# A change to a kernel

A Trainium2 kernel in Tile. Each change is traced through the code before it is run; then its result is given, and at the end why.

## The inputs

From the reference program:

~~~python
D_MODEL = 1024
BATCH = 1
SEQ = 256
DEPTH = 2
HEAD_DIM = 64
D_MIX = D_MODEL
POOL_WIDTH = D_MIX // 4
POOL_WINDOWS = (2, 4, 8, 16)
POOL_GROUP = POOL_WIDTH // len(POOL_WINDOWS)
MOBA_WIDTH = D_MIX // 4
MOBA_HEADS = MOBA_WIDTH // HEAD_DIM
MOBA_BLOCK = 256
MOBA_TOPK = 3
MOBA_QCHUNK = 32
DIL_WIDTH = D_MIX // 4
DIL_HEADS = DIL_WIDTH // HEAD_DIM
DILATIONS = ((128, 1), (512, 4), (2048, 16))
CONV_WIDTH = D_MIX - POOL_WIDTH - MOBA_WIDTH - DIL_WIDTH
CONV_KERNEL = 31
ROPE_THETA = 500000.0
ROPE_DIMS = HEAD_DIM // 4
D_FF = 2816
RMS_EPS = 1e-6
LN_EPS = 1e-5
NEG_INF = -1e30
OFF_POOL = 0
OFF_MOBA = OFF_POOL + POOL_WIDTH
OFF_DIL = OFF_MOBA + 3 * MOBA_WIDTH
OFF_CONV = OFF_DIL + 3 * DIL_WIDTH
D_IN = OFF_CONV + 2 * CONV_WIDTH
GRID_W = 64
CTX_LEN = 256
EPS = 1e-6
NEG_INF_2 = -1e30
MIX_WIDTH = D_MODEL
A_GROUPS = 4
A_CHUNK = 128
A_WIDTH = MIX_WIDTH // 2
A_GDIM = A_WIDTH // A_GROUPS
B_HEADS = 8
B_WIDTH = MIX_WIDTH - A_WIDTH
B_HDIM = B_WIDTH // B_HEADS
def setup_inputs(seed=0):
    out = dict(first_inputs(seed))
    for name, value in second_inputs(seed + 1).items():
        if name != "x":
            out[name + "_2"] = value
    return out
def setup_inputs(seed=0):
    import zlib
    import numpy as np
    out = dict(_drawn_inputs(seed))
    spreads = {}
    factors = {'conv_b': 6.396,
     'conv_ln_b': 8.0,
     'a_b_s_2': 3.235,
     'a_v_g_2': 5.624,
     'b_rpb_2': 6.343,
     'c_q_g_2': 8.0,
     'c_k_g_2': 8.0,
     'conv_b_2': 5.417}
    for name, (base, spread) in spreads.items():
        noise = np.random.default_rng([zlib.crc32(name.encode()), seed]).standard_normal(out[name].shape)
        drawn = base * np.exp(spread * noise) if base else spread * noise
        out[name] = __import__('jax').numpy.asarray(drawn.astype(out[name].dtype))
    for name, factor in factors.items():
        out[name] = (out[name] * factor).astype(out[name].dtype)
    return out
~~~

## The kernel

This version passes the check below. Parts that the changes do not touch are left out, as marked.

~~~python
import math
from contextlib import ExitStack
import numpy as np
import concourse.bass as bass
import concourse.tile as tile
from concourse import mybir
F32 = mybir.dt.float32
F32R = mybir.dt.float32r
I32 = mybir.dt.int32
AF = mybir.ActivationFunctionType
ALU = mybir.AluOpType
AX = mybir.AxisListType
PSUM = bass.MemoryType.PSUM
NOSYNC = mybir.DependencyInfo(mybir.DependencyClass.NoSync, mybir.DependencyReason.DATA)
D, DFF, S = 1024, 2816, 256
KD, KF = D // 128, DFF // 128
NEG = -1e30
NPOOL, PRB = 8, 3
NMM, NSP, NPY = 2, 3, 1
NHOLD = 2
HK, KM = 1, 1
KN = 20
EM = 6
RA, RB = 0.45, 2.4
SCALE = 0.125
RSQRT = (0.27405939, -4.24202642, 5.26542766, -0.903489949, 1.70681203)
TWO_PI = 2.0 * math.pi
def _const_tables():
    col = {}
    parts = []
    def put(name, arr):
        arr = np.asarray(arr, np.float32).reshape(128, -1)
        o = sum(p.shape[1] for p in parts)
        col[name] = (o, o + arr.shape[1])
        parts.append(arr)
# ... lines 36 to 39 left out
    dm = np.where(cnt > 0, np.log(np.maximum(cnt, 1).astype(np.float64)), NEG)
    for name, m in (("causal", cm), ("dil", dm)):
        put(name, np.concatenate([m[:128, :128], m[128:, :256]], axis=1))
    wnd = np.array([[2, 4], [8, 16]])
# ... lines 44 to 55 left out
def _rpb_index():
    q, k = np.arange(256)[:, None], np.arange(256)[None, :]
    r, qc, kr, kc = q // 64, q % 64, k // 64, k % 64
    c0 = np.clip(qc - 8, 0, 48)
    inside = (kc >= c0) & (kc < c0 + 16)
    idx = (kr - r + 7) * 31 + (kc - qc + 15)
    return np.where(inside, idx, 15 * 31)
def _cols(v):
    v = np.asarray(v)
    return np.ascontiguousarray(v.reshape(-1, 128).T)
def _fm(w, n0, n1):
    w = np.asarray(w)[:, n0:n1]
    return w.reshape(-1, 128, (n1 - n0) // 256, 256).transpose(2, 1, 0, 3)
def _tm(w, n0, n1, width=512):
    w = np.asarray(w)[:, n0:n1]
    return w.reshape(-1, 128, (n1 - n0) // width, width).transpose(2, 1, 0, 3)
_QKV = ((256, 768), (1024, 1536), (768, 1024), (1536, 1792))
def _layout(inputs):
# ... lines 74 to 94 left out
    def put(name, arr):
        o = sum(p.shape[1] for p in parts)
        col[name] = (o, o + arr.shape[1])
        parts.append(arr)
    for n in ("ffn1_norm", "mix_norm", "ffn2_norm", "pool_scale", "conv_w", "conv_b", "conv_ln_g",
              "conv_ln_b", "a_v_g_2", "conv_w_2", "conv_b_2", "norm_g_2", "c_2", "c_ctx_2", "b_ada_2"):
        put(n, _cols(x[n]))
# ... lines 102 to 109 left out
_PLAIN = ["final_norm", "w_ada_2", "b_ada_2", "norm_g_2", "a_b_s_2", "c_q_g_2", "c_k_g_2"]
def build(tc, a, out, col, ccol, stop=99):
    nc = tc.nc
    V, A, P, T = nc.vector, nc.scalar, nc.gpsimd, nc.tensor
    with ExitStack() as ctx:
        _build(ctx, tc, nc, V, A, P, T, a, out, col, ccol, stop)
def _build(ctx, tc, nc, V, A, P, T, a, out, col, ccol, stop):
    def pool(name, bufs, space=None, stack=None, side=None):
        kw = dict(space=space) if space is not None else {}
        if side is not None:
            kw["side"] = side
        return (stack or ctx).enter_context(tc.tile_pool(name=name, bufs=bufs, reuse_waits="tile", **kw))
# ... lines 122 to 129 left out
    xs = res.tile([128, 2, D], F32, name="xs")
    xc = res.tile([128, 2, D], F32, name="xc")
    cst = const.tile([128, a["consts"].shape[1]], F32, name="cst")
    par = const.tile([128, a["params"].shape[1]], F32, name="par")
# ... lines 134 to 139 left out
    junk = res.tile([128, 512], F32, name="junk")
    xT = [res.tile([128, KD, 512], F32R, name=n) for n in ("xTh", "xTl")]
    def C(name):
        lo, hi = ccol[name]
        return cst[:, lo:hi]
    def pcol(name, i):
        lo, _ = col[name]
        return par[:, lo + i:lo + i + 1]
# ... lines 148 to 151 left out
    def load_w(src, split=2):
        srcs = src if isinstance(src, list) else [src]
        k, n = sum(x.shape[1] for x in srcs), srcs[0].shape[2]
        raw = wraw.tile([128, 2048], F32, name="raw")[:, :k * n].rearrange("p (k n) -> p k n", n=n)
        k0 = 0
        for x in srcs:
            nc.sync.dma_start(raw[:, k0:k0 + x.shape[1]], x)
            k0 += x.shape[1]
        hi = whi.tile([128, 2048], F32R, name="hi")[:, :k * n].rearrange("p (k n) -> p k n", n=n)
        lo = wlo.tile([128, 2048], F32R, name="lo")[:, :k * n].rearrange("p (k n) -> p k n", n=n)
        step = -(-k // split)
        behind = hold.pop(0) if hold else ()
        for k0 in range(0, k, step):
            s = slice(k0, min(k, k0 + step))
            f = A.activation(hi[:, s], raw[:, s], AF.Copy)
            e = V.tensor_tensor(lo[:, s], raw[:, s], hi[:, s].bitcast(F32), op=ALU.subtract)
            for x, y in zip((f, e), behind):
                after(x, y)
        last_lo[:] = [e]
        return hi, lo
    def mm3(ps, l, r, li, ri, start, stop):
        lh, ll = l[0][li], l[1][li]
        rh, rl = r[0][ri], r[1][ri]
        f = T.matmul(ps, lh, rh, start=start, stop=False, skip_group_check=True)
        T.matmul(ps, lh, rl, start=False, stop=False, skip_group_check=True)
        e = T.matmul(ps, ll, rh, start=False, stop=stop, skip_group_check=True)
        return f, e
    def after(first, last):
        tc.add_manual_dep(first.ins, last.ins.name, NOSYNC, reason="groups of one bank in turn")
    def split(hi, lo, src, scale=None):
        return (A.activation(hi, src, AF.Copy),
                V.tensor_tensor(lo, src, hi.bitcast(F32), op=ALU.subtract))
    def rsqrt(v, n, root=1.0):
        y, t, u, w = (small.tile([128, n], F32, name=f"rs{i}", tag=f"rs{i}_{n}") for i in range(4))
# ... lines 186 to 192 left out
        V.scalar_tensor_tensor(u, t, RSQRT[1], t, op0=ALU.add, op1=ALU.mult)
        V.scalar_tensor_tensor(w, t, RSQRT[3], t, op0=ALU.add, op1=ALU.mult)
        V.scalar_tensor_tensor(u, u, RSQRT[2], y, op0=ALU.add, op1=ALU.mult)
        last_rsqrt[:] = [V.scalar_tensor_tensor(w, w, RSQRT[4], u, op0=ALU.add, op1=ALU.mult)]
        return w
    def rstd(ssum, n, count, eps):
        v = small.tile([128, n], F32, name="rv", tag=f"rv{n}")
        V.tensor_scalar(v, ssum, count * eps, None, op0=ALU.add)
        return rsqrt(v, n, math.sqrt(count))
    def sumsq(tts):
        ss = small.tile([128, 4, 2], F32, name="ss")
        for tt in tts:
            for h in range(2):
                A.activation(junk, xs[:, tt, h * 512:(h + 1) * 512], AF.Square,
                             accum_out=ss[:, tt, h:h + 1])
        return ss
    def rms_cols(ss, t0, nt):
        v = small.tile([128, nt], F32, name="ssv", tag=f"ssv{nt}")
        V.scalar_tensor_tensor(v, ss[:, t0:t0 + nt, 0], D * 1e-6, ss[:, t0:t0 + nt, 1],
                               op0=ALU.add, op1=ALU.add)
        return rsqrt(v, nt, math.sqrt(D))
    class Norm1:
        def __init__(self, gname, l):
            self.gain, self.l = gname, l
            self.ss, self.done = None, 0
        def half(self):
            h, self.done = self.done, self.done + 1
            if h == 0:
                self.ss = small.tile([128, 2, 2], F32, name="ssp")
# ... lines 222 to 224 left out
            for k in range(4 * h, 4 * h + 4, 2):
                ps = tp.tile([128, 2, 256], F32, name="xtp", tag="tp")
# ... lines 227 to 230 left out
                for kk in range(2):
                    g = pcol(self.gain, self.l * KD + k + kk)
                    hi, lo = xT[0][:, k + kk, :256], xT[1][:, k + kk, :256]
                    A.activation(hi, ps[:, kk], AF.Copy, scale=g)
                    V.scalar_tensor_tensor(lo, ps[:, kk], g, hi.bitcast(F32),
                                           op0=ALU.mult, op1=ALU.subtract)
        def finish(self):
            while self.done < 2:
                self.half()
            r = rms_cols(self.ss, 0, 2)
            pr = tp.tile([128, 256], F32, name="prb", tag="tp")
            for tt in range(2):
                T.matmul(pr[:, tt * 128:(tt + 1) * 128], r[:, tt:tt + 1].to_broadcast([128, 128]), ident,
                         start=True, stop=True)
            rb = pn.tile([128, 256], F32, name="rb", tag="dg")
            A.activation(rb, pr, AF.Copy)
            return r, rb
    def fm_pair(mm, w, mcols, n, name):
        ps = mm.tile([128, 2, n], F32, name=name, tag="mm")
        last = None
        for j in range(2):
            for k in range(KD):
                f, e = mm3(ps[:, j], w, xT, (slice(None), k, slice(j * 128, (j + 1) * 128)),
                           (slice(None), k, slice(0, n)), k == 0, k == KD - 1)
                if k == 0 and last is not None:
                    after(f, last)
            last = e
        return ps
    def ffn1(norm, nxt, wg, wu, wd, l, after_mixer, nside=0, early=None, between=None):
        with ExitStack() as st:
            work = pool("fwork", 2, stack=st, side="right")
            hp = pool("fh", 1, stack=st, side="right")
            banks = [pool(n, b, PSUM, st) for n, b in (("fa", 2), ("fb", 4))]
# ... lines 264 to 266 left out
            rh = small.tile([128, 2], F32, name="rh")
            V.tensor_scalar(rh, r, 0.5, None, op0=ALU.mult)
            hT = [hp.tile([128, KF, 256], F32R, name=n) for n in ("hTh", "hTl")]
            for m in range(0, KF, 2):
# ... lines 271 to 276 left out
                g = work.tile([128, 2, 256], F32, name="g")
                V.tensor_tensor(g, pg, rb[:, None, :].to_broadcast([128, 2, 256]), op=ALU.mult)
                A.activation(g, g, AF.Silu)
                h = work.tile([128, 2, 256], F32, name="h")
# ... lines 281 to 285 left out
            for half in range(2):
                bank = banks[half == (nxt is None)]
                py = [bank.tile([128, 512], F32, name="py", tag="mm") for _ in range(2)]
# ... lines 289 to 303 left out
    def rope_tables():
        with ExitStack() as st:
            w = pool("rwork", 1, stack=st)
            pi = w.tile([128, 2], I32, name="pi")
            nc.sync.dma_start(pi, a["pos"])
            pf = w.tile([128, 2], F32, name="pf")
            V.tensor_copy(pf, pi)
            ang = w.tile([128, 2, 8], F32, name="ang")
            for tt in range(2):
                V.tensor_scalar(ang[:, tt], C("inv"), pf[:, tt:tt + 1], None, op0=ALU.mult)
            kk = w.tile([128, 2, 8], F32, name="kk")
            big = 12582912.0
            V.tensor_scalar(kk, ang, 1.0 / TWO_PI, big, op0=ALU.mult, op1=ALU.add)
            V.tensor_scalar(kk, kk, big, None, op0=ALU.subtract)
            rem, left = TWO_PI, []
            for bits in (6, 14, 22):
# ... lines 320 to 330 left out
    def bc_mid(ap, n):
        return ap[:, None, :].to_broadcast([128, n, ap.shape[-1]])
    def mixer1(norm, nxt, l):
        w_fm, w_tm, w_out = a["w_in_fm"][l], a["w_in_tm"][l], a["w_out"][l]
        with ExitStack() as st:
            work = pool("mwork", 2, stack=st)
            keep = pool("mkeep", 1, stack=st)
            ta = pool("mta", 2, PSUM, st)
            mm = pool("mmm", 4, PSUM, st)
# ... lines 340 to 346 left out
            ga = pn.tile([128, 2, 256], F32, name="ga", tag="xv", bufs=3)
            V.tensor_tensor(ga, pa, rb2, op=ALU.mult)
            gg = pn.tile([128, 2, 256], F32, name="gg", tag="xv", bufs=3)
            V.tensor_tensor(gg, pg, rb2, op=ALU.mult)
            A.activation(gg, gg, AF.Tanh, scale=0.5)
            hc = keep.tile([128, 2, 30 + 256], F32, name="hc")
            P.memset(hc[:, :, 0:30], 0.0)
            V.scalar_tensor_tensor(hc[:, :, 30:], gg, 1.0, ga, op0=ALU.add, op1=ALU.mult)
            qkv = keep.tile([128, 2, 1536], F32, name="qkv")
            def qkv_part(n):
                cw = [load_w(w_tm[n][:, k0:k0 + 4]) for k0 in (0, 4)]
                pq = [mm.tile([128, 512], F32, name="pq", tag="mm") for _ in range(2)]
                for k in range(KD):
                    for tt in range(2):
                        mm3(pq[tt], xT, cw[k // 4], (slice(None), k, slice(tt * 128, tt * 128 + 128)),
                            (slice(None), k % 4), k == 0, k == KD - 1)
                for tt in range(2):
                    A.activation(qkv[:, tt, n * 512:(n + 1) * 512], pq[tt], AF.Copy,
                                 scale=r[:, tt:tt + 1])
            def scores(qo, mask, name):
                v8 = qkv[:, :, qo:qo + 512].rearrange("p t (h d) -> p t h d", d=64)
                t1, t2 = v8[:, :, :, 0:8], v8[:, :, :, 8:16]
                cb, sb = (t[:, :, None, :].to_broadcast([128, 2, 8, 8]) for t in (cs, sn))
                rt = [work.tile([128, 2, 8, 8], F32, name=f"rt{i}", bufs=1) for i in range(4)]
                P.tensor_tensor(rt[0], t1, cb, op=ALU.mult)
                P.tensor_tensor(rt[1], t2, sb, op=ALU.mult)
                P.tensor_tensor(rt[2], t2, cb, op=ALU.mult)
                P.tensor_tensor(rt[3], t1, sb, op=ALU.mult)
                P.tensor_tensor(t1, rt[0], rt[1], op=ALU.subtract)
                P.tensor_tensor(t2, rt[2], rt[3], op=ALU.add)
                qkT = keep.tile([128, 4, 256], F32, name="qkT")
                for tt in range(2):
                    ps = tp.tile([128, 4, 128], F32, name="pqk", tag="tp")
                    for b in range(4):
                        T.transpose(ps[:, b], qkv[:, tt, qo + b * 128:qo + (b + 1) * 128], ident)
                    A.activation(qkT[:, :, tt * 128:(tt + 1) * 128], ps, AF.Copy)
                e0 = work.tile([128, 4, 128], F32, name="e0", bufs=1)
                e1 = work.tile([128, 4, 256], F32, name="e1", bufs=1)
                mx = small.tile([128, 8], F32, name="mx")
                den = small.tile([128, 8], F32, name="den")
                for qt in range(2):
                    nk = 128 + 128 * qt
                    pss = [ta.tile([128, 2, nk], F32, name="ps", tag="ta") for _ in range(2)]
                    for i in range(2):
                        for par in range(2):
                            hs = slice(64 * par, 64 * par + 64)
                            T.matmul(pss[par][:, i], qkT[hs, i, qt * 128:qt * 128 + 128], qkT[hs, 2 + i, 0:nk],
                                     start=True, stop=True)
                    mk = mask[:, 0:128] if qt == 0 else mask[:, 128:384]
                    for par in range(2):
                        e = (e0, e1)[qt][:, 2 * par:2 * par + 2]
                        c0 = 4 * qt + 2 * par
                        mc = slice(c0, c0 + 2)
                        V.scalar_tensor_tensor(e, pss[par], SCALE, bc_mid(mk, 2), op0=ALU.mult, op1=ALU.add)
                        V.reduce_max(mx[:, mc], e, axis=AX.X, negate=True)
                        for i in range(2):
                            A.activation(e[:, i], e[:, i], AF.Exp, bias=mx[:, c0 + i:c0 + i + 1],
                                         accum_out=den[:, c0 + i:c0 + i + 1])
                        V.reciprocal(den[:, mc], den[:, mc])
                        V.tensor_tensor(e, e, den[:, mc, None].to_broadcast([128, 2, nk]), op=ALU.mult)
                pt0 = keep.tile([128, 4, 256], F32, name=f"pt0{name}")
                pt1 = keep.tile([128, 4, 128], F32, name=f"pt1{name}")
                for src, ko, dst in ((e0, 0, pt0[:, :, 0:128]), (e1, 0, pt0[:, :, 128:256]), (e1, 128, pt1)):
                    ps = tp.tile([128, 4, 128], F32, name="ppt", tag="tp")
                    for h in range(4):
                        T.transpose(ps[:, h], src[:, h, ko:ko + 128], ident)
                    A.activation(dst, ps, AF.Copy)
                return pt0, pt1
            def values(pt, vo, m0):
                pt0, pt1 = pt
                for j in range(2):
                    ps = ta.tile([128, 256], F32, name="pyv", tag="ta")
                    for tt in range(2):
                        for s in range(2):
                            h, c = 2 * j + s, 2 * s + j
                            T.matmul(ps[64 * s:64 * s + 64, 128 * tt:256], qkv[:, tt, vo + h * 64:vo + h * 64 + 64],
                                     (pt0, pt1)[tt][:, c], start=tt == 0, stop=tt == 1, skip_group_check=True)
                    split(mixT[0][:, m0 + j], mixT[1][:, m0 + j], ps)
            def pool_mix(pp):
                up = keep.tile([128, 2, 16 + 256], F32, name="up")
                P.memset(up[:, :, 0:16], 0.0)
                V.tensor_tensor(up[:, :, 16:], pp, rb2, op=ALU.mult)
                s2 = work.tile([128, 2, 272], F32, name="s2", bufs=1)
                P.tensor_tensor(s2[:, :, 1:], up[:, :, 1:], up[:, :, :-1], op=ALU.add)
                s4 = work.tile([128, 2, 272], F32, name="s4", bufs=1)
                P.tensor_tensor(s4[:, :, 3:], s2[:, :, 3:], s2[:, :, 1:-2], op=ALU.add)
                s8 = work.tile([128, 272], F32, name="s8", bufs=1)
                P.tensor_tensor(s8[:, 7:], s4[:, 1, 7:], s4[:, 1, 3:-4], op=ALU.add)
                s16 = work.tile([128, 272], F32, name="s16", bufs=1)
                P.tensor_tensor(s16[:, 15:], s8[:, 15:], s8[:, 7:-8], op=ALU.add)
                sums = ((s2[0:64, 0], s4[64:128, 0]), (s8[0:64], s16[64:128]))
                pl = keep.tile([128, 2, 256], F32, name="pl")
                rw, rc = C("pool_rw"), C("pool_rc").rearrange("p (j t) -> p j t", j=2)
                for j in range(2):
                    for s in range(2):
                        hs = slice(64 * s, 64 * s + 64)
                        sv = sums[j][s]
                        e = work.tile([128, 16], F32, name="pe16")
                        P.tensor_tensor(e[hs], sv[:, 16:32], rc[hs, j], op=ALU.mult)
                        P.tensor_tensor(pl[hs, j, 0:16], e[hs], up[hs, j, 16:32], op=ALU.subtract)
                        V.scalar_tensor_tensor(pl[hs, j, 16:], sv[:, 32:], rw[hs, j:j + 1], up[hs, j, 32:],
                                               op0=ALU.mult, op1=ALU.subtract)
                for j in range(2):
                    ps = tp.tile([128, 256], F32, name="pps", tag="tp")
                    for s in range(2):
                        hs = slice(64 * s, 64 * s + 64)
                        T.matmul(ps[hs], poolw[hs, l, j, :], pl[hs, j, :], start=True, stop=True)
                    sc = pcol("pool_scale", l * 2 + j)
                    A.activation(mixT[0][:, j], ps, AF.Copy, scale=sc)
                    V.scalar_tensor_tensor(mixT[1][:, j], ps, sc, mixT[0][:, j].bitcast(F32),
                                           op0=ALU.mult, op1=ALU.subtract)
            def conv_module():
                yc = keep.tile([128, 2, 256], F32, name="yc")
                yp = keep.tile([128, 256], F32, name="yp")
                for t in range(NPOOL):
                    pr = work.tile([128, 256], F32, name="pr", bufs=PRB)
                    A.activation(pr if t else yp, hc[:, 1, t:t + 256], AF.Copy,
                                 scale=pcol("conv_w", (l * 31 + t) * 2 + 1))
                    if t:
                        P.tensor_tensor(yp, yp, pr, op=ALU.add)
                for j, t0 in ((0, 0), (1, NPOOL)):
                    for t in range(t0, 31):
                        w = pcol("conv_w", (l * 31 + t) * 2 + j)
                        src = hc[:, j, t:t + 256]
                        if t == t0:
                            V.tensor_scalar(yc[:, j], src, w, None, op0=ALU.mult)
                        else:
                            V.scalar_tensor_tensor(yc[:, j], src, w, yc[:, j], op0=ALU.mult, op1=ALU.add)
                V.tensor_tensor(yc[:, 1], yc[:, 1], yp, op=ALU.add)
                for j in range(2):
                    A.activation(yc[:, j], yc[:, j], AF.Identity, scale=0.5, bias=pcol("conv_b", l * 2 + j))
                pm = ta.tile([128, 256], F32, name="pm", tag="ta")
                for j in range(2):
                    T.matmul(pm, mean.to_broadcast([128, 128]), yc[:, j], start=j == 0, stop=j == 1)
                for j in range(2):
                    V.tensor_tensor(yc[:, j], yc[:, j], pm, op=ALU.subtract)
                sq = work.tile([128, 2, 272], F32, name="sq", tag="s2", bufs=1)[:, :, :256]
                A.activation(sq, yc, AF.Square)
                pv = tp.tile([128, 2], F32, name="pv", tag="tp")
                for tt in range(2):
                    for j in range(2):
                        T.matmul(pv[:, tt:tt + 1], sq[:, j, tt * 128:tt * 128 + 128], mean,
                                 start=j == 0 and tt == 0, stop=j == 1, skip_group_check=True)
                rl = rstd(pv, 2, 1.0, 1e-5)
                prl = tp.tile([128, 256], F32, name="prl", tag="tp")
                for tt in range(2):
                    T.matmul(prl[:, tt * 128:(tt + 1) * 128], rl[:, tt:tt + 1].to_broadcast([128, 128]),
                             ident, start=True, stop=True)
                for j in range(2):
                    V.tensor_tensor(yc[:, j], yc[:, j], prl, op=ALU.mult)
                    A.activation(yc[:, j], yc[:, j], AF.Identity, scale=pcol("conv_ln_g", l * 2 + j),
                                 bias=pcol("conv_ln_b", l * 2 + j))
                th = work.tile([128, 2, 272], F32, name="th", tag="s4", bufs=1)[:, :, :256]
                A.activation(th, yc, AF.Tanh, scale=0.5)
                V.scalar_tensor_tensor(yc, th, 1.0, yc, op0=ALU.add, op1=ALU.mult)
                A.activation(mixT[0][:, 6:8], yc, AF.Copy, scale=0.5)
                V.scalar_tensor_tensor(mixT[1][:, 6:8], yc, 0.5, mixT[0][:, 6:8].bitcast(F32),
                                       op0=ALU.mult, op1=ALU.subtract)
            qkv_part(0)
            pp = fm_pair(mm, load_w(w_fm[2]), 0, 256, "pp")
            pt_moba = scores(0, C("causal"), "m")
            qkv_part(1)
            pool_mix(pp)
            qkv_part(2)
            pt_dil = scores(512, C("dil"), "d")
            conv_module()
            values(pt_moba, 1024, 2)
            values(pt_dil, 1280, 4)
            po = [[mm.tile([128, 512], F32, name="po", tag="mm") for _ in range(2)] for _ in range(2)]
            for k0 in range(0, KD, 2):
                cw = load_w(w_out[k0 // 2])
                def part(k, half):
                    for tt in range(2):
                        mm3(po[tt][half], mixT, cw, (slice(None), k, slice(tt * 128, tt * 128 + 128)),
                            (slice(None), k - k0, slice(half * 512, half * 512 + 512)), k == 0, k == KD - 1)
                ks = (k0, k0 + 1)
                for k, half in ([(k, h) for k in ks for h in range(2)] if k0 < KD - 2 else
                                [(k, h) for h in range(2) for k in ks]):
                    part(k, half)
                    if k == KD - 1:
# ... lines 527 to 529 left out
                        if half == 0:
                            nxt.half()
    def row_bc(src, n=128):
        return src.rearrange("(o d) -> o d", o=1).to_broadcast([n, src.shape[0]])
    scr = ctx.enter_context(tc.tile_pool(name="scr", bufs=1, space=bass.MemoryType.DRAM))
    sc_c = const.tile([128, 2, KD], F32, name="sc_c")
    ones = const.tile([128, 1], F32, name="ones")
    P.memset(ones, 1.0)
    mean = const.tile([128, 1], F32, name="mean")
    P.memset(mean, 1.0 / 256)
    poolw = const.tile([128, 2, 2, 64], F32, name="poolw")
    cs = const.tile([128, 2, 8], F32, name="cs")
    sn = const.tile([128, 2, 8], F32, name="sn")
    def setup():
        nc.sync.dma_start(par[:, 16:], a["params"][:, 16:])
        for s, n in enumerate(("c_2", "c_ctx_2")):
            lo, hi = col[n]
            A.activation(sc_c[:, s], par[:, lo:hi], AF.Silu)
        yield
        nc.sync.dma_start(cst[:, 128:], a["consts"][:, 128:])
        nc.sync.dma_start(poolw, a["pool_w"])
        nc.sync.dma_start(xc, a["ctx_2"].rearrange("(t p) d -> p t d", p=128))
        rope_tables()
        yield
    mods = [(const.tile([128, 6, KD, 2], F32, name=f"modc{l}"),
             scr.tile([2, 2, 2, 512], F32, name=f"rows{l}")) for l in range(2)]
    aacc = [res.tile([128, 1024], F32, name=f"aacc{s}") for s in range(2)]
    def ada(l, v):
        modc, rows = mods[l]
        ns = 2 if l == 0 or v < 2 else 1
        for k in range(KD):
            if k % 2 == 0:
                raw = wraw.tile([128, 2048], F32, name="raw").rearrange("p (k n) -> p k n", k=2)
# ... lines 563 to 575 left out
        ps = tp.tile([128, 512], F32, name="par_", tag="tp")[:nr]
# ... lines 577 to 581 left out
        br = pn.tile([128, 512], F32, name="abr", tag="xv", bufs=3)[:nr]
# ... lines 583 to 585 left out
        V.tensor_tensor(br, ps, br, op=ALU.add)
        if v % 3 < 2:
            pt = tp.tile([128, 4, 128], F32, name="padt", tag="tp")[:, :, :nr]
# ... lines 589 to 593 left out
        else:
            i = v // 3
            gp = pn.tile([128, 512], F32, name="agp", tag="xv", bufs=3)[:nr]
# ... lines 597 to 603 left out
    def ada_steps(l):
        for v in range(6):
            yield from ada(l, v)
    side = [ada_steps(l) for l in range(2)]
    owed, left = [0.0], [0]
    def side_steps(n):
        owed[0], left[0] = 0.0, n
    def tick(n, l=0):
        owed[0] += n
        while owed[0] >= 1 and left[0] > 0:
            owed[0] -= 1
            left[0] -= 1
            next(side[l], None)
    def block1():
        norms = [Norm1(g, l) for l in range(2) for g in ("ffn1_norm", "mix_norm", "ffn2_norm")] + [None]
        for l in range(2):
            n = norms[3 * l:]
            ffn1(n[0], n[1], a["ffn1_gate"][l], a["ffn1_up"][l], a["ffn1_down"][l], l, False, RA, (setup(), None)[l])
            mixer1(n[1], n[2], l)
            ffn1(n[2], n[3], a["ffn2_gate"][l], a["ffn2_up"][l], a["ffn2_down"][l], l, True, (RA, 0.0)[l],
                 between=(None, even_ctx)[l])
    def final_norm1():
        ss = sumsq((0, 1))
        r = rms_cols(ss, 0, 2)
        for h in range(2):
            hs = slice(512 * h, 512 * h + 512)
            gB = pn.tile([128, 512], F32, name="gB", tag="xv", bufs=3)
            nc.sync.dma_start(gB, row_bc(a["final_norm"][hs]))
            for tt in range(2):
                V.scalar_tensor_tensor(xs[:, tt, hs], xs[:, tt, hs], r[:, tt:tt + 1], gB,
                                       op0=ALU.mult, op1=ALU.mult)
    def X(tt):
        return xs[:, tt] if tt < 2 else xc[:, tt - 2]
    def modulation(l, i, ns):
        modc = mods[l][0]
        t = pn.tile([128, KD, 2], F32, name="acol")
        lo = col["norm_g_2"][0] + (l * 4 + 2 * i) * KD
        V.scalar_tensor_tensor(t[:, :, 0:ns], modc[:, 1 + 3 * i, :, 0:ns], 1.0,
                               par[:, lo:lo + KD, None].to_broadcast([128, KD, ns]),
                               op0=ALU.add, op1=ALU.mult)
        return t, modc[:, 3 * i]
    def squares(tt, dst):
        for h in range(2):
            A.activation(junk, X(tt)[:, h * 512:(h + 1) * 512], AF.Square, accum_out=dst[:, h:h + 1])
    def stats2(s):
        ss = small.tile([128, 2, 2], F32, name="ssp")
        for t in range(2):
            squares(2 * s + t, ss[:, t])
        r = rms_cols(ss, 0, 2)
        dg = pn.tile([128, 2, 128], F32, name="dg")
        for t in range(2):
            V.tensor_scalar(dg[:, t], ident, r[:, t:t + 1], None, op0=ALU.mult)
        return dg
    def prenorm2(s, mod, src=None, dg=None):
# ... lines 658 to 660 left out
        for k in range(0, KD, 2):
            ps = tp.tile([128, 2, 256], F32, name="xtp", tag="tp")
            v = pn.tile([128, 2, 256], F32, name="xv", bufs=3)
            for kk in range(2):
                ks = slice((k + kk) * 128, (k + kk + 1) * 128)
                for t in range(2):
                    o = ps[:, kk, t * 128:(t + 1) * 128]
                    if dg is None:
                        T.transpose(o, src[:, t, ks], ident)
                    else:
                        T.matmul(o, X(2 * s + t)[:, ks], dg[:, t], start=True, stop=True)
                A.activation(v[:, kk], ps[:, kk], AF.Identity, scale=acol[:, k + kk, s:s + 1],
                             bias=shift[:, k + kk, s:s + 1])
            parts.append(split(xT[0][:, k:k + 2, cs_], xT[1][:, k:k + 2, cs_], v))
        return parts
    def gate_rows(rows, i, ns):
        for s in range(ns):
            nc.sync.dma_start(aacc[s], row_bc(rows[i, s].rearrange("h n -> (h n)")))
        return aacc
    def post_evict(src, tt, c0, gB, ysb, ss, i):
        n = src.shape[-1]
        A.activation(junk[:, :n], src, AF.Square, accum_out=ss[:, tt, i:i + 1])
        def gated():
            V.tensor_tensor(ysb[:, tt, c0:c0 + n], src, gB[:, c0:c0 + n], op=ALU.mult)
        if i < 2:
            gated()
        else:
            return gated
    def post_apply(tt, ysb, ss, gated, dst=None):
        if gated:
            v = small.tile([128, 1], F32, name="ssv", tag="ssv1")
# ... lines 692 to 702 left out
    def tm_tiles(mms, lhs, w, tts, name, cut=False):
        cw = [load_w(w[:, k0:k0 + 4]) for k0 in (0, 4)]
        for i, tt in enumerate(tts):
            n = 256 if cut and tt == tts[-1] else 512
            for c0 in range(0, 512, n):
                ps = mms[min(i, len(mms) - 1)].tile([128, 512], F32, name=name, tag="mm")[:, :n]
                for k in range(KD):
                    mm3(ps, lhs, cw[k // 4], (slice(None), k, slice(tt * 128, tt * 128 + 128)),
                        (slice(None), k % 4, slice(c0, c0 + n)), k == 0, k == KD - 1)
                yield (tt, ps, c0) if cut else (tt, ps)
    def fm_wide(mm, w, j, name, streams=(0, 1)):
        ps = mm.tile([128, 512], F32, name=name, tag="mm")
        for s in streams if len(streams) == 1 else (None,):
            cs_ = slice(0, 512) if s is None else slice(256 * s, 256 * s + 256)
            for k in range(KD):
                mm3(ps[:, cs_], w, xT, (slice(None), k, slice(j * 128, (j + 1) * 128)),
                    (slice(None), k, cs_), k == 0, k == KD - 1)
        return ps
    def mm3_pair(ps, l, r, lf, rf):
        halves = [slice(64 * s, 64 * s + 64) for s in range(2)]
        for li, ri in ((0, 0), (0, 1), (1, 0)):
            for s, hs in enumerate(halves):
                T.matmul(ps[s], l[li][(hs,) + lf], r[ri][(hs,) + rf], start=(li, ri) == (0, 0),
                         stop=li == 1, skip_group_check=True)
    def transpose_to(dst, e, nb):
        ps = tp.tile([128, nb, 128], F32, name="ppt", tag="tp")
        for b in range(nb):
            T.transpose(ps[:, b], e[:, b * 128:(b + 1) * 128], ident)
        A.activation(dst, ps, AF.Copy)
    def pv_pair(py, v, pt, cols, nkt, last):
        ends = []
        for kt in range(nkt):
            for s in range(2):
                f = T.matmul(py[64 * s:64 * s + 64], v[:, kt, cols[s]], pt[s][:, kt], start=kt == 0,
                             stop=kt == nkt - 1, skip_group_check=True)
                if kt == 0:
                    for e in last:
                        after(f, e)
                if kt == nkt - 1:
                    ends.append(f)
        return ends
    def tile_after(tt, ysb, ss, gated, mod, sq, dst=None):
# ... lines 745 to 750 left out
        for h in range(2):
# ... lines 752 to 754 left out
            else:
                f = A.activation(ysb[:, tt, hs], X(tt)[:, hs], AF.Copy, scale=r)
        if t:
            def norm():
                parts = prenorm2(s, mod, ysb[:, 2 * s:2 * s + 2])
                if ysb.shape[1] == 2:
                    hold[:] = [()] + [parts[HK]] * NHOLD
            return norm
    def out_norm(l, ns, w_out, lhs, mms, keep, mod):
        rows = mods[l][1]
        ysb = keep.tile([128, 2 * ns, D], F32, name="ysb")
        ss = small.tile([128, 4, 3], F32, name="ss3")
        sq = [small.tile([128, 2, 2], F32, name="ssp") for _ in range(2)]
# ... lines 768 to 782 left out
    def even_ctx():
        carry.append(modulation(0, 0, 2))
        prenorm2(1, carry[0], dg=stats2(1))
    def mixer_even(l, mod, mod_next):
# ... lines 787 to 789 left out
        with ExitStack() as st:
            st0 = ExitStack()
            gm = pool("egm", 1, stack=st0, side="right")
            keep = pool("ekeep", 1, stack=st)
            qT = [keep.tile([128, 4, 512], F32R, name=n) for n in ("qTh", "qTl")]
            kT = [keep.tile([128, 4, 512], F32R, name=n) for n in ("kTh", "kTl")]
            vb = keep.tile([128, 4, 512], F32, name="vb")
            vn = gm.tile([128, 4, 512], F32, name="vn")
            u = [t[:, h * 512:h * 512 + 512] for t in aacc for h in range(2)]
            st6 = small.tile([128, 4, 6], F32, name="st6")
            mv = small.tile([128, 4, 2], F32, name="mv")
            def gmlp():
                wst = pn.tile([128, 4, 128], F32, name="wst", tag="xv", bufs=3)
                nc.sync.dma_start(wst, a["a_w_s_t"])
                bsB = pn.tile([128, 4, 128], F32, name="bsB", tag="xv", bufs=3)
                nc.sync.dma_start(bsB.rearrange("p g i -> p (g i)"),
                                  row_bc(a["a_b_s_2"][l // 2].rearrange("g i -> (g i)")))
                for g in range(4):
                    ps = tp.tile([128, 4, 128], F32, name="psg", tag="tp")
                    for tt in tts:
                        T.matmul(ps[:, tt], vn[:, tt, g * 128:(g + 1) * 128], wst[:, g], start=True, stop=True)
                    ya = pn.tile([128, 4, 128], F32, name="ya", tag="xv", bufs=3)
                    V.scalar_tensor_tensor(ya, ps, pcol("a_v_g_2", g), bc_mid(bsB[:, g], 4),
                                           op0=ALU.mult, op1=ALU.add)
                    ya = ya.rearrange("p t i -> p (t i)")
                    V.tensor_tensor(u[g], ya, u[g], op=ALU.mult)
            with ExitStack() as st2:
# ... lines 817 to 821 left out
                def va(tt):
                    ps = mm.tile([128, 512], F32, name="pva", tag="mm")
                    for k in range(KD):
                        mm3(ps, xT, cva[k // 4], (slice(None), k, slice(tt * 128, tt * 128 + 128)),
                            (slice(None), k % 4), k == 0, k == KD - 1)
                    A.activation(vn[:, tt], ps, AF.Gelu_apprx_tanh)
                    V.bn_stats(st6[:, tt], vn[:, tt])
                    V.bn_aggr(mv[:, tt], st6[:, tt])
                def u_part(c, w, streams):
                    cs_ = slice(256 * streams[0], 256 * streams[-1] + 256)
                    for j in range(2):
                        ps = fm_wide(mm, w, j, "pfm", streams)
                        A.activation(u[2 * c + j][:, cs_], ps[:, cs_], AF.Gelu_apprx_tanh)
# ... lines 835 to 843 left out
                for tt in tts:
                    V.tensor_scalar(vn[:, tt], vn[:, tt], mv[:, tt, 0:1], rv[:, tt:tt + 1],
                                    op0=ALU.subtract, op1=ALU.mult)
                gmlp()
                for c in range(2):
# ... lines 849 to 855 left out
            with ExitStack() as st2:
                work = pool("ework2", 4, stack=st2, side="right")
                sp = pool("esp", NSP, PSUM, st2)
                pyp = pool("epy", NPY, PSUM, st2)
                def biases(i):
                    rp = []
                    for s in range(2):
                        rp.append(pn.tile([128, 2, 256], F32, name="rp", tag="xv", bufs=3))
                        nc.sync.dma_start(rp[s], a["rpb"][2 * i + s])
                    return rp
                def weights(i, qt, rp):
                    ps = [sp.tile([128, 512], F32, name="psx", tag="s") for _ in range(2)]
                    mm3_pair(ps, qT, kT, (i, slice(qt * 128, qt * 128 + 128)), (i,))
                    mx = small.tile([128, 2], F32, name="mx2", bufs=4)
                    den = small.tile([128, 2], F32, name="den2", bufs=4)
                    es = [work.tile([128, 512], F32, name="ex") for _ in range(2)]
                    pt = [work.tile([128, 4, 128], F32, name="ptx") for _ in range(2)]
                    for s, e in enumerate(es):
                        V.scalar_tensor_tensor(e[:, :256], ps[s][:, :256], SCALE, rp[s][:, qt], op0=ALU.mult,
                                               op1=ALU.add)
                        A.activation(e[:, 256:], ps[s][:, 256:], AF.Copy, scale=SCALE)
                        V.reduce_max(mx[:, s:s + 1], e, axis=AX.X, negate=True)
                        A.activation(e, e, AF.Exp, bias=mx[:, s:s + 1], accum_out=den[:, s:s + 1])
# ... lines 879 to 882 left out
                for i in range(4):
                    rp = biases(i)
                    if i == 0:
                        ahead = []
                        for tt, ps in tm_tiles([mm], xT, w_tm[1], tts, "pvb"):
                            A.activation(vb[:, tt], ps, AF.Copy)
                            if tt in (0, 1):
                                ahead.append(weights(i, len(ahead), rp))
                        for g in range(4):
                            split(mixT[0][:, g], mixT[1][:, g], u[g])
                    py = pyp.tile([128, 2, 256], F32, name="pyb")
# ... lines 894 to 898 left out
                    ps = [sp.tile([128, 2, 256], F32, name="psc", tag="s") for _ in range(2)]
# ... lines 900 to 903 left out
                    for s in range(2):
                        mx = small.tile([128, 2], F32, name="mx2", bufs=4)
                        den = small.tile([128, 2], F32, name="den2", bufs=4)
                        V.reduce_max(mx, ps[s], axis=AX.X, negate=True)
                        V.tensor_scalar(mx, mx, SCALE, None, op0=ALU.mult)
                        e = work.tile([128, 512], F32, name="ex")
                        for qt in range(2):
                            A.activation(e[:, qt * 256:qt * 256 + 256], ps[s][:, qt], AF.Exp, bias=mx[:, qt:qt + 1],
                                         scale=SCALE, accum_out=den[:, qt:qt + 1])
                        V.reciprocal(den, den)
                        for qt in range(2):
                            V.tensor_scalar(e[:, qt * 256:qt * 256 + 256], e[:, qt * 256:qt * 256 + 256],
                                            den[:, qt:qt + 1], None, op0=ALU.mult)
                        pt.append(work.tile([128, 4, 128], F32, name="ptx"))
# ... lines 918 to 925 left out
    def conv_taps(ps, m, l, dst, nseg):
        w = [pcol("conv_w_2", (l * 3 + t) * 2 * KF + m) for t in range(3)]
        A.activation(dst, ps, AF.Identity, scale=w[1], bias=pcol("conv_b_2", l * 2 * KF + m))
        p3 = ps.rearrange("p (s t) -> p s t", s=nseg)
        d3 = dst.rearrange("p (s t) -> p s t", s=nseg)
        V.scalar_tensor_tensor(d3[:, :, 1:], p3[:, :, :-1], w[0], d3[:, :, 1:], op0=ALU.mult, op1=ALU.add)
        V.scalar_tensor_tensor(d3[:, :, :-1], p3[:, :, 1:], w[2], d3[:, :, :-1], op0=ALU.mult, op1=ALU.add)
    def conv_ffn(l, ns, mod_next, dst=None):
# ... lines 934 to 936 left out
        with ExitStack() as st:
# ... lines 938 to 940 left out
            ysb = xc if ns == 1 else keep.tile([128, 2 * ns, D], F32, name="ysb")
            ss = small.tile([128, 4, 3], F32, name="ss3")
            sq = [small.tile([128, 2, 2], F32, name="ssp") for _ in range(2)] if dst is None else None
            gmax = max(g1 - g0 for g0, g1 in groups)
            hT = [keep.tile([128, gmax, n], F32R, name=nm) for nm in ("chh", "chl")]
            tts = tuple(range(2 * ns))
            side_steps(24)
            def act(pa, pg, ms, hi, lo, nseg):
                shape = [128, len(pa), 256 * nseg]
                ta = work.tile([128, 512], F32, name="ta")[:, :shape[1] * shape[2]]
                tg = work.tile([128, 512], F32, name="tg")[:, :shape[1] * shape[2]]
                ta, tg = (t.rearrange("p (j t) -> p j t", j=shape[1]) for t in (ta, tg))
                for j, m in enumerate(ms):
                    conv_taps(pa[j], m, l, ta[:, j], nseg)
                    conv_taps(pg[j], KF + m, l, tg[:, j], nseg)
                A.activation(tg, tg, AF.Silu)
                V.tensor_tensor(ta, ta, tg, op=ALU.mult)
                split(hi, lo, ta)
            def down(half, g0, g1, tail):
                cols = [[(0, 256), (256, 512)] if tail and t == tts[-1] else [(0, 512)] for t in tts]
                ps = [[mm.tile([128, 512], F32, name="pyd", tag="mm")[:, :c1 - c0] for c0, c1 in cols[t]] for t in tts]
                def one(t, k, cw, kb, i=None):
                    for j, (c0, c1) in enumerate(cols[t]):
                        if i in (None, j):
                            mm3(ps[t][j], hT, cw, (slice(None), k, slice(t * 128, t * 128 + 128)),
                                (slice(None), k - kb, slice(c0, c1)), k == 0, k == g1 - g0 - 1)
# ... lines 967 to 982 left out
            def down_last(g0, g1):
                cw = [load_w([w_down[h][:, k:k + 2] for h in range(2)]) for k in range(g0, g1, 2)]
                for t in tts:
                    ps = [mm.tile([128, 512], F32, name="pyd", tag="mm") for _ in range(2)]
                    for k in range(g1 - g0):
                        if t == tts[-1] and k == KM:
                            later.pop()()
                        for h in range(2):
                            mm3(ps[h], hT, cw[k // 2], (slice(None), k, slice(t * 128, t * 128 + 128)),
                                (slice(None), 2 * h + k % 2), k == 0, k == g1 - g0 - 1)
                    yield t, ps
# ... lines 994 to 1020 left out
                def evict(tt, ps, half, c0):
                    n, i, c0 = ps.shape[-1], half + (c0 > 0), half * 512 + c0
                    yv = ysb[:, tt, c0:c0 + n]
                    if len(groups) == 1:
                        return post_evict(ps, tt, c0, gt[tt // 2], ysb, ss, i)
                    if g0 == 0:
                        A.activation(yv, ps, AF.Copy)
                        return
                    V.tensor_tensor(yv, ps, yv, op=ALU.add)
                    if last:
                        return post_evict(yv, tt, c0, gt[tt // 2], ysb, ss, i)
                def finish(tt, gated):
                    f = tile_after(tt, ysb, ss, gated, mod, sq, dst)
                    if f:
                        later.append(f)
# ... lines 1036 to 1049 left out
    def mixer_odd(l, mod_next):
        w_qkv, w_out = a["w_qkv"], a["w_out_c"]
        mixT = [t[:, :, 256:] for t in xT]
        with ExitStack() as st:
            keep = pool("okeep", 1, stack=st)
            qT = keep.tile([128, 16, 256], F32R, name="qTo")
            kT = [keep.tile([128, 4, 512], F32R, name=n) for n in ("kToh", "kTol")]
# ... lines 1057 to 1062 left out
            gq = work.tile([128, 2, 64], F32, name="gq")
# ... lines 1064 to 1066 left out
            tab = work.tile([128, 2, 2, 4, 32], F32, name="tab")
# ... lines 1068 to 1071 left out
            ssk = small.tile([128, 4, 4], F32, name="ssk")
            ssx = [small.tile([128, 2, 8], F32, name=f"ssx{c}") for c in range(2)]
            rq = []
            def head_sumsq(src, dst, nh):
                sq = work.tile([128, 512], F32, name="sq", tag="eo", bufs=4).rearrange("p (h d) -> p h d", d=64)[:, :nh]
                A.activation(sq.rearrange("p h d -> p (h d)"), src, AF.Square)
                V.reduce_sum(dst, sq, axis=AX.X)
            def rope(src, tb, nh):
                t = [work.tile([128, 8, 32], F32, name=f"rp{i}")[:, :nh] for i in range(4)]
                for i, o in enumerate((0, 32, 0, 32)):
                    V.tensor_tensor(t[i], src[:, :, o:o + 32], bc_mid(tb[:, i], nh), op=ALU.mult)
                return t
            pending = []
            def behind(f, *args):
                pending.append((f, args))
            def flush():
                for f, args in pending:
                    f(*args)
                pending.clear()
            def transpose_q(qs, dst):
                ps = tp.tile([128, 4, 128], F32, name="pqt", tag="tp")
                for b in range(4):
                    T.transpose(ps[:, b], qs[:, b].bitcast(F32), ident)
                A.activation(dst, ps, AF.Copy)
            def transpose_k(kd, tt):
                ps = tp.tile([128, 4, 128], F32, name="pkt", tag="tp")
                for g in range(4):
                    T.transpose(ps[:, g], kd[:, g].rearrange("p s d -> p (s d)"), ident)
                split(*(t[:, :, tt * 128:(tt + 1) * 128] for t in kT), ps)
            def q_part(c):
                for tt, pq in tm_tiles([mm], xT, w_qkv[c], (0, 1), "pq"):
# ... lines 1103 to 1105 left out
                    qr = pn.tile([128, 512], F32, name="qr", tag="xv", bufs=3)
# ... lines 1107 to 1109 left out
                    for h0 in (0, 4):
                        qs = pn.tile([128, 4, 128], F32R, name="qs", tag="xv", bufs=3)
# ... lines 1112 to 1114 left out
                rs = small.tile([128, 16], F32, name=f"rq{c}")
# ... lines 1116 to 1118 left out
            for tt, pk in tm_tiles([mm], xT, w_qkv[2], (0, 1, 2, 3), "pkv"):
# ... lines 1120 to 1125 left out
                kd = pn.tile([128, 4, 2, 64], F32, name="kd", tag="xv", bufs=3)
# ... lines 1127 to 1140 left out
            def attend(i):
                py = pyp.tile([128, 256], F32, name="pyo")
# ... lines 1143 to 1145 left out
                for qt in range(2):
                    qs = slice(qt * 128, qt * 128 + 128)
                    ps = [sp.tile([128, 512], F32, name="pso") for _ in range(2)]
# ... lines 1149 to 1153 left out
                    mx = small.tile([128, 2], F32, name="mx2", bufs=4)
                    den = small.tile([128, 2], F32, name="den2", bufs=4)
                    sc = rq[i // 4][:, qt, 2 * (i % 4):2 * (i % 4) + 2]
                    es = [work.tile([128, 512], F32, name="eo", bufs=4) for _ in range(2)]
                    pt = [work.tile([128, 4, 128], F32, name="pto", bufs=4) for _ in range(2)]
# ... lines 1159 to 1187 left out
def kernel(**inputs):
    import concourse.bacc as bacc
    from concourse.bass_utils import run_bass_kernel_spmd
    arrays, col, ccol = _layout(inputs)
    nc = bacc.Bacc("TRN2", target_bir_lowering=False, num_devices=1)
    aps = {n: nc.dram_tensor(f"in_{n}", v.shape, mybir.dt.from_np(v.dtype), kind="ExternalInput").ap()
           for n, v in arrays.items()}
    out = nc.dram_tensor("out_0", (S, D), F32, kind="ExternalOutput").ap()
    with tile.TileContext(nc) as tc:
        build(tc, aps, out, col, ccol)
    r = run_bass_kernel_spmd(nc, [{f"in_{n}": v for n, v in arrays.items()}], core_ids=[0])
    return r.results[0]["out_0"].reshape(1, S, D)
~~~

## The check

Each version is built for the chip and then run in the instruction-level simulator with its race detector on. The run must end, and the outputs must be finite and agree with the reference within bounds. A version can fail by a data race, a semaphore race, a deadlock, NaN or inf, wrong values, a read of memory that it has not written, or a refusal by the build. The simulator fills memory that was never written with NaN and refuses most reads of bytes that still belong to an earlier tile. Tile gives a tile its slot at its first write; tiles of one tag take their slots in the order in which the code first writes them, while other ready work may be reordered; a deadlock over slots is found when the kernel is built. The race detector takes semaphore waits and drains, with what follows from them, as order. Queue order serves between TensorE's matmuls and transposes, except in the row-tile case below; on another engine it does not order a compute instruction's write after an earlier compute instruction's read, whatever the distance. It also counts as data races, when nothing orders them, two engines on one PSUM bank and 32-partition quadrant, reads included; two matmuls from different row tiles of one tiling mode into one bank and quadrant; and two Pool instructions in which different Q7 cores both read or both write the same 16 partitions, the cores being counted from each operand's start partition. A wait on an engine's compute instruction covers its earlier compute instructions. Most reads of SBUF or PSUM bytes last written under another tensor's name are refused, padding included.

## Change 1, to the kernel above

~~~diff
--- before.py
+++ after.py
@@ -15,7 +15,6 @@
 D, DFF, S = 1024, 2816, 256
 KD, KF = D // 128, DFF // 128
 NEG = -1e30
-NPOOL, PRB = 8, 3
 NMM, NSP, NPY = 2, 3, 1
 NHOLD = 2
 HK, KM = 1, 1
@@ -368,12 +367,12 @@
                 t1, t2 = v8[:, :, :, 0:8], v8[:, :, :, 8:16]
                 cb, sb = (t[:, :, None, :].to_broadcast([128, 2, 8, 8]) for t in (cs, sn))
                 rt = [work.tile([128, 2, 8, 8], F32, name=f"rt{i}", bufs=1) for i in range(4)]
-                P.tensor_tensor(rt[0], t1, cb, op=ALU.mult)
-                P.tensor_tensor(rt[1], t2, sb, op=ALU.mult)
-                P.tensor_tensor(rt[2], t2, cb, op=ALU.mult)
-                P.tensor_tensor(rt[3], t1, sb, op=ALU.mult)
-                P.tensor_tensor(t1, rt[0], rt[1], op=ALU.subtract)
-                P.tensor_tensor(t2, rt[2], rt[3], op=ALU.add)
+                V.tensor_tensor(rt[0], t1, cb, op=ALU.mult)
+                V.tensor_tensor(rt[1], t2, sb, op=ALU.mult)
+                V.tensor_tensor(rt[2], t2, cb, op=ALU.mult)
+                V.tensor_tensor(rt[3], t1, sb, op=ALU.mult)
+                V.tensor_tensor(t1, rt[0], rt[1], op=ALU.subtract)
+                V.tensor_tensor(t2, rt[2], rt[3], op=ALU.add)
                 qkT = keep.tile([128, 4, 256], F32, name="qkT")
                 for tt in range(2):
                     ps = tp.tile([128, 4, 128], F32, name="pqk", tag="tp")
@@ -457,22 +456,19 @@
                                            op0=ALU.mult, op1=ALU.subtract)
             def conv_module():
                 yc = keep.tile([128, 2, 256], F32, name="yc")
-                yp = keep.tile([128, 256], F32, name="yp")
-                for t in range(NPOOL):
-                    pr = work.tile([128, 256], F32, name="pr", bufs=PRB)
-                    A.activation(pr if t else yp, hc[:, 1, t:t + 256], AF.Copy,
+                for t in range(31):
+                    pr = work.tile([128, 256], F32, name="pr", bufs=3)
+                    A.activation(pr if t else yc[:, 1], hc[:, 1, t:t + 256], AF.Copy,
                                  scale=pcol("conv_w", (l * 31 + t) * 2 + 1))
                     if t:
-                        P.tensor_tensor(yp, yp, pr, op=ALU.add)
-                for j, t0 in ((0, 0), (1, NPOOL)):
-                    for t in range(t0, 31):
-                        w = pcol("conv_w", (l * 31 + t) * 2 + j)
-                        src = hc[:, j, t:t + 256]
-                        if t == t0:
-                            V.tensor_scalar(yc[:, j], src, w, None, op0=ALU.mult)
-                        else:
-                            V.scalar_tensor_tensor(yc[:, j], src, w, yc[:, j], op0=ALU.mult, op1=ALU.add)
-                V.tensor_tensor(yc[:, 1], yc[:, 1], yp, op=ALU.add)
+                        P.tensor_tensor(yc[:, 1], yc[:, 1], pr, op=ALU.add)
+                for t in range(31):
+                    w = pcol("conv_w", (l * 31 + t) * 2)
+                    src = hc[:, 0, t:t + 256]
+                    if t == 0:
+                        V.tensor_scalar(yc[:, 0], src, w, None, op0=ALU.mult)
+                    else:
+                        V.scalar_tensor_tensor(yc[:, 0], src, w, yc[:, 0], op0=ALU.mult, op1=ALU.add)
                 for j in range(2):
                     A.activation(yc[:, j], yc[:, j], AF.Identity, scale=0.5, bias=pcol("conv_b", l * 2 + j))
                 pm = ta.tile([128, 256], F32, name="pm", tag="ta")
@@ -503,9 +499,9 @@
                 V.scalar_tensor_tensor(mixT[1][:, 6:8], yc, 0.5, mixT[0][:, 6:8].bitcast(F32),
                                        op0=ALU.mult, op1=ALU.subtract)
             qkv_part(0)
+            qkv_part(1)
+            pt_moba = scores(0, C("causal"), "m")
             pp = fm_pair(mm, load_w(w_fm[2]), 0, 256, "pp")
-            pt_moba = scores(0, C("causal"), "m")
-            qkv_part(1)
             pool_mix(pp)
             qkv_part(2)
             pt_dil = scores(512, C("dil"), "d")
~~~

### Trace

1. The diff, hunk by hunk.
 - Constants: `NPOOL, PRB = 8, 3` is removed.
 - `scores`: six `tensor_tensor` calls move from `P` to `V`. They touch `rt0`..`rt3` (SBUF, one slot each), the `qkv` slices `t1`, `t2`, and `cs`, `sn`.
 - `conv_module`: `yp` is removed. Channel block j=1 is formed by 31 ScalarE copies, the first into `yc[:, 1]` and the others into `pr` (literal `bufs=3`), plus 30 Pool adds into `yc[:, 1]`. Block j=0 keeps its 31 taps on VectorE, and the final join of `yp` is removed.
 - Call order: `qkv_part(0), fm_pair, scores, qkv_part(1)` becomes `qkv_part(0), qkv_part(1), scores, fm_pair`. This touches the PSUM tag "mm" (4 slots), the weight tags raw/hi/lo, and the tags "tp" and "ta".

2. Removed names. Does a printed line still use `NPOOL`, `PRB` or `yp`? Their printed uses, among them `range(NPOOL)`, `((0, 0), (1, NPOOL))`, `bufs=PRB` and the adds on `yp`, are all replaced or removed. The pool constants `NMM, NSP, NPY` stay. The lines left out of `mixer1` cannot be checked, and nothing printed points to a use there.

3. Rope operands on VectorE. `t1` comes from `v8[:, :, :, 0:8]`: 128 partitions, then (step 1536, 2), (64, 8), (1, 8). `cb` is (8, 2), (0, 8), (1, 8). `rt[0]` is dense [128,2,8,8].
 - Is a pattern with three free dims legal on VectorE? The Trainium skill describes an operand as a start address with step/num pairs in a 4-D layout and gives `s3s3d3_tt` as three 3-D patterns. Three free dims fit this, with the partitions carried by the channel count.
 - Everything is fp32 in SBUF, so the PSUM limit on inputs does not arise.
 - Each input starts at partition 0. The two-quadrant hang condition therefore never has an A instruction.

4. Rope dependencies. The first trip reads `t1` from `qkv[:, :, 0:512]`, written by the ScalarE copies of `qkv_part(0)` for tt=0 and tt=1.
 - The fifth op, `V.tensor_tensor(t1, rt[0], rt[1], op=ALU.subtract)`, overwrites `t1`, which ops 1 and 4 read. The sixth overwrites `t2`, read by ops 2 and 3.
 - Could VectorE queue order be the only protection? Queue order would not be enough for the detector, but these are tracked tile accesses with no critical section. Tile generates a wait for each RAW and WAR pair here, the same-engine pairs on VectorE included.
 - `rt[2]` and `rt[3]` are fully written by ops 3 and 4 before op 6 reads them. The formulas remain t1·cos − t2·sin and t2·cos + t1·sin.
 - In the second call (`qo=512`), `rt0`..`rt3` are new tiles in the same single slots. Their first writes wait for the release of the earlier readers, ops 5 and 6 of the first call, which depend on nothing later. No slot cycle forms.

5. The readers after rope are `T.transpose(ps[:, b], qkv[:, tt, qo + b * 128:...])`. They read both the rotated columns (VectorE) and the untouched columns (ScalarE). All 512 columns have been written under the name `qkv`, and the dependency on the writer now names VectorE where it named Pool.

6. Conv block 1, by hand.
 - t=0: `A.activation(pr if t else yc[:, 1], hc[:, 1, 0:256], AF.Copy, scale=pcol(...,1))` writes the whole of `yc[:, 1]`. The `pr` of that trip is never written or read, so it takes no slot.
 - t=1: ScalarE writes `pr` in slot 0, and Pool adds it to `yc[:, 1]`. t=2 takes slot 1 and t=3 slot 2.
 - t=4: slot 0 is needed again, so ScalarE waits for Pool's add of t=1. That add needs only `yc[:, 1]` from t=0 and `pr` of t=1, both earlier on ScalarE.
 - t=15: the same slot is reused from t=12.
 - t=30: source `hc[:, 1, 30:286]` ends exactly at the tile width 30+256.
 There are 30 adds over 31 taps, so no tap is lost or counted twice.

7. Does the longer chain deadlock ScalarE against Pool? Each wait points to a smaller t or to the copy of the same t: the copy of t waits for the add of t−3, and the add of t waits for the copy of t and the add of t−1. Pool's other work in this scope (`pool_mix` sums, memsets) is created earlier and waits for nothing in the conv. The chain is acyclic.

8. Pool accesses. `P.tensor_tensor(yc[:, 1], yc[:, 1], pr, op=ALU.add)` has every operand in SBUF and starting at partition 0 over 128 partitions. Core k reads and writes only partitions 16k..16k+15 in each add, so no two cores share partitions across adds. The in-place write uses an identical pattern to its input. WAR and RAW between consecutive adds are also tracked accesses of one tile.

9. `yc` is shared by two engines: Pool holds bytes 1024..2047 of each partition and VectorE bytes 0..1023. Do they overlap? `yc[:, 0]` and `yc[:, 1]` are disjoint 256-element runs, so running both together is no race. The later `A.activation(yc[:, j], yc[:, j], AF.Identity, ...)` waits for VectorE at j=0 and for Pool at j=1. The statistics matmuls read after that.

10. Coefficients. Previously j=1 used `(l * 31 + t) * 2 + 1`, and the new copy uses the same. For j=0 the new index `(l * 31 + t) * 2` equals the old one. Products are rounded in fp32 before the adds, and `yc[:, 1]` is summed in order 0..30 instead of in two partial sums. That changes last bits only.

11. Call order and PSUM. The first writes in tag "mm" after the earlier pair `pa`, `pg` are now pq0, pq0', pq1, pq1', pp, pq2, pq2'. With 4 slots, `pp` may need a slot of an earlier tile. The `pq` of part 0 is released by its ScalarE copies into `qkv`, and `pa`, `pg` by their VectorE multiplies by `rb2`. Neither waits for `pp`. The next pair needs the slots of part 1, also released by copies. `pp` itself is read by `pool_mix`, whose VectorE multiply needs only `pp` and `rb2`. No cycle.

12. Weights. `fm_pair(mm, load_w(w_fm[2]), ...)` loads one set after the four of the two parts. Earlier sets are read by matmuls that come earlier in code, so they are released. The pool's buffer count is left out, but `qkv_part` still holds two sets at once, as before, and `fm_pair` one. `hold` is filled only by `norm` in `tile_after`, in the second block's path. Where the first block starts relative to that is not printed, and either way it only adds NoSync edges behind earlier splits.

13. Data needed by the new order. `scores(0, ...)` reads columns 0..511, produced by part 0 with `_QKV[0]` = (256, 768). `fm_pair` still reads `xT[..., :256]`. The code that overwrites that region is `nxt.half()`, at the end of the mixer. `scores(512)` reads part 1's columns, and `values` reads part 2's.

14. Space. `yp` returns 1 KiB per partition, `pr` keeps three slots, and no tag grows. No PSUM tile is added.

15. Weighing. No step yielded a fault. The riskiest new access is the Pool/ScalarE accumulation in `yc[:, 1]` beside VectorE on `yc[:, 0]`. It is closed by the disjoint halves and by `P.tensor_tensor(yc[:, 1], yc[:, 1], pr, op=ALU.add)`, whose inputs are all tracked tiles. What uncertainty remains lies in the omitted lines and in the builder's slot handling. The version is expected to pass.

Verdict before the run: it passes the check (chance of passing: 93 in 100).

### Result

The version passed the check. It also gave the right result on a Trainium2 chip.

## Why change 1 passed

A near version was refused by the build:

~~~text
ValueError: I-2658: Engine Pool is invalid for TensorScalarPtr instruction. Must be DVE. A scalar_tensor_tensor runs only on the Vector engine (DVE), and the compiler refuses the program. Use nc.vector.scalar_tensor_tensor
  line 1170, in _build: block1()
  line 613, in block1: mixer1(n[1], n[2], l)
  line 503, in mixer1: conv_module()
  line 466, in conv_module: E.scalar_tensor_tensor(yc[:, j], src, w, yc[:, j], op0=ALU.mult, op1=ALU.add)
~~~

From that version to this one:

~~~diff
--- before.py
+++ after.py
@@ -457,12 +457,17 @@
             def conv_module():
                 yc = keep.tile([128, 2, 256], F32, name="yc")
-                for j, E in ((1, P), (0, V)):
-                    for t in range(31):
-                        w = pcol("conv_w", (l * 31 + t) * 2 + j)
-                        src = hc[:, j, t:t + 256]
-                        if t == 0:
-                            E.tensor_scalar(yc[:, j], src, w, None, op0=ALU.mult)
-                        else:
-                            E.scalar_tensor_tensor(yc[:, j], src, w, yc[:, j], op0=ALU.mult, op1=ALU.add)
+                for t in range(31):
+                    pr = work.tile([128, 256], F32, name="pr", bufs=3)
+                    A.activation(pr if t else yc[:, 1], hc[:, 1, t:t + 256], AF.Copy,
+                                 scale=pcol("conv_w", (l * 31 + t) * 2 + 1))
+                    if t:
+                        P.tensor_tensor(yc[:, 1], yc[:, 1], pr, op=ALU.add)
+                for t in range(31):
+                    w = pcol("conv_w", (l * 31 + t) * 2)
+                    src = hc[:, 0, t:t + 256]
+                    if t == 0:
+                        V.tensor_scalar(yc[:, 0], src, w, None, op0=ALU.mult)
+                    else:
+                        V.scalar_tensor_tensor(yc[:, 0], src, w, yc[:, 0], op0=ALU.mult, op1=ALU.add)
                 for j in range(2):
                     A.activation(yc[:, j], yc[:, j], AF.Identity, scale=0.5, bias=pcol("conv_b", l * 2 + j))
~~~

The easiest place to break is the engine move in `conv_module`: block 1 of the 31-tap convolution leaves VectorE, and a tap's multiply-and-add in one `scalar_tensor_tensor` is not open to Pool. The near version ran `E.scalar_tensor_tensor(yc[:, j], src, w, yc[:, j], ...)` with `E` equal to `P` for j=1. The build refused it: "Engine Pool is invalid for TensorScalarPtr instruction. Must be DVE." That rule comes from the message.

This version splits the tap. ScalarE multiplies with `A.activation(pr if t else yc[:, 1], ..., AF.Copy, scale=...)`, and Pool only adds with `P.tensor_tensor(yc[:, 1], yc[:, 1], pr, op=ALU.add)`, all in SBUF. The GPSIMD reference describes such an add on that engine. Among the taps, the fused form remains only as `V.scalar_tensor_tensor(yc[:, 0], ...)`.

The split brings a producer and consumer over three `pr` slots. The copy at t=4 reuses the slot of t=1 and waits for an add that needs only earlier work, so there is no cycle. Tile orders these tracked accesses. Each add starts at partition 0 for every operand, so each Q7 core stays on its own 16 partitions. VectorE works on the other half of `yc`.

The trace in hindsight. The forecast was right. Steps 6 to 9 decided it: 31 copies, 30 adds, three slots, disjoint halves of `yc`. One detail of step 11 is false: by its own order and with four slots, the pair of part 2 needs the slots of the second `pq` of part 0 and the first `pq` of part 1, not both slots of part 1. Both are released by copies into `qkv`, so its conclusion of no cycle stands. Step 8 checked memory and partitions of the Pool add but did not ask whether Pool accepts the instruction itself, which is the point on which the near version failed. Steps 2, 11 and 12 leaned on left-out lines of `mixer1`, on the first users of tag "mm", and on the unprinted weight buffer counts. The result settles that the build finds no slot cycle in the new call order, that VectorE accepts the rope operands, and that the new summation order stays within bounds. The chip gave the right result too.

To carry over. When a loop moves from VectorE to Pool, check each instruction kind against the engine as well as its operands: `scalar_tensor_tensor` is refused on Pool, while a plain fp32 `tensor_tensor` add with every operand in SBUF and starting at partition 0 is accepted. Then trace the slot reuse that the split creates.
